# A change to a kernel

A Trainium2 kernel in raw Bass. Each change is traced through the code before it is run; then its result is given, and at the end why.

## The inputs

From the reference program:

~~~python
D_MODEL = 1024
BATCH = 1
SEQ = 512
DEPTH = 2
DEC_BATCH = 8
DEC_SEQ = 4
PAST_LEN = 4096
PAGE_SIZE = 128
N_EVEN = (DEPTH + 1) // 2
N_ODD = DEPTH // 2
N_VMIX = max(N_ODD - 1, 0)
MIX_A = D_MODEL // 2
H_A = 4
DV_A = MIX_A // H_A
DK_A = DV_A // 2
KA_DIM = H_A * DK_A
GK_RANK = 16
GK_NORM = 16.0
MIX_B = D_MODEL - MIX_A
H_B = 4
DV_B = MIX_B // H_B
N_B = 128
KB_DIM = H_B * N_B
SPLIT_SIZES = (KA_DIM, KA_DIM, MIX_A, MIX_A, GK_RANK, KB_DIM, KB_DIM, MIX_B, MIX_B)
IN_EVEN = sum(SPLIT_SIZES)
CHUNK = 64
LB_FLOOR = 1e-20
N_C = 64
H_C = D_MODEL // N_C
D_DECAY_LORA = 64
D_AAA_LORA = 64
D_MV_LORA = 32
D_GATE_LORA = 128
FFN_DIM = -(-8 * D_MODEL // (3 * 256)) * 256
PLE_DIM = 256
RMS_EPS = 1e-6
GN_EPS = 64e-5
kernel_name = 'gla_hgrn2_rwkv7_hybrid_step'
~~~

The reference program's inputs, by name, type and shape:

~~~text
x_prompt: float32 [1, 512, 1024]
x_sample: float32 [8, 4, 1024]
p_prompt: float32 [2, 1, 512, 256]
p_sample: float32 [2, 8, 4, 256]
state_gla: float32 [1, 8, 4, 64, 128]
state_hgrn: float32 [1, 8, 4, 128, 128]
state_rwkv: float32 [1, 8, 16, 64, 64]
state_shift: float32 [1, 8, 1024]
norm_mix: float32 [2, 1024]
norm_ffn: float32 [2, 1024]
norm_ple: float32 [2, 1024]
norm_final: float32 [1024]
w_in_even: float32 [1, 1024, 3600]
w_gk2: float32 [1, 16, 256]
b_gk: float32 [1, 256]
gla_norm: float32 [1, 128]
hgrn_gamma: float32 [1, 512]
hgrn_norm: float32 [1, 128]
w_out_even: float32 [1, 1024, 1024]
rw_mu: float32 [1, 6, 1024]
rw_wr: float32 [1, 1024, 1024]
rw_wk: float32 [1, 1024, 1024]
rw_wv: float32 [1, 1024, 1024]
rw_wo: float32 [1, 1024, 1024]
rw_w0: float32 [1, 1024]
rw_w1: float32 [1, 1024, 64]
rw_w2: float32 [1, 64, 1024]
rw_a0: float32 [1, 1024]
rw_a1: float32 [1, 1024, 64]
rw_a2: float32 [1, 64, 1024]
rw_v0: float32 [0, 1024]
rw_v1: float32 [0, 1024, 32]
rw_v2: float32 [0, 32, 1024]
rw_g1: float32 [1, 1024, 128]
rw_g2: float32 [1, 128, 1024]
rw_kk: float32 [1, 1024]
rw_ka: float32 [1, 1024]
rw_rk: float32 [1, 16, 64]
rw_lnw: float32 [1, 1024]
rw_lnb: float32 [1, 1024]
w_ffn_gate: float32 [2, 1024, 2816]
w_ffn_up: float32 [2, 1024, 2816]
w_ffn_down: float32 [2, 2816, 1024]
w_ple: float32 [2, 256, 1024]
w_ple_gate: float32 [2, 1024, 1024]
~~~

## The kernel

This version passes the check below. Parts that the changes do not touch are left out, as marked.

~~~python
from contextlib import ExitStack
import numpy as np
import concourse.bass as bass
from concourse import mybir
F32 = mybir.dt.float32
F32R = mybir.dt.float32r
ACT = mybir.ActivationFunctionType
ALU = mybir.AluOpType
ds = bass.ds
P = 128
D = 1024
KT = D // P
TP = 512
NB, ST = 8, 4
TS = NB * ST
T = TP + TS
# ... lines 17 to 28 left out
HC, NC = 16, 64
CO = 32
NCO = T // CO
# ... lines 32 to 35 left out
    def done(self, step):
        self.n += 1
        assert (self.name, step) not in self.seen, (self.name, step)
        self.seen[self.name, step] = self.n
        return self.sem, 1
# ... lines 41 to 44 left out
    def at(self, step):
        if self.known is not None:
            return self.sem, self.known[self.name, step]
        return self.sem, 1
# ... lines 49 to 61 left out
    for level in range(1, LEVELS + 1):
# ... lines 63 to 74 left out
    for level in range(1, 6):
# ... lines 76 to 85 left out
def trunk(nc, a, o, known, seen, stop=99):
    ctx = ExitStack()
    with ctx:
# ... lines 89 to 92 left out
        class Section:
            def __init__(self, name):
                def signal(by):
                    return Signal(sem(f"{name}_{by}"), f"{name}_{by}", seen, known)
# ... lines 97 to 100 left out
        xs = sb("x_split", [P, 2 * KT * T], F32R)
# ... lines 102 to 112 left out
        MIXC = 30016
        mix_byte = (nc.sbuf_base + 31) // 32 * 32
        mix = sb("mix", [P, MIXC])
        ps = ctx.enter_context(nc.psum_tensor("ps", [P, 8, 512], F32))
# ... lines 117 to 123 left out
        bank_free = [sem("banksA_read"), sem("banksB_read")]
# ... lines 125 to 133 left out
        X = (xh, xl)
# ... lines 135 to 163 left out
        used = {}
# ... lines 165 to 170 left out
        def each(eng, n, name, body, first=0):
# ... lines 172 to 214 left out
        def unit_products(pe, name, i, s, ready=None, freed=False):
# ... lines 216 to 219 left out
            pe.wait_ge(bank_free[s], use)
# ... lines 221 to 231 left out
        def pe_stage(pe, name, ready=None, freed=False):
# ... lines 233 to 236 left out
            first = 0
            if ready is not None:
                for s in range(len(units)):
                    unit_products(pe, name, 0, s, ready if s == 0 else None, freed and n == 1)
                first = 1
# ... lines 242 to 270 left out
        nrm = cols(38 * T, 2, T)
# ... lines 272 to 292 left out
        def act_embed(act):
            act.dma_start(ident[:, :], a["ident"][:, 0:P]).then_inc(x_in, 16)
            act.dma_start(xtok[:, 0:4, :], a["x_prompt"][0].rearrange("(a p) d -> p a d", p=P)).then_inc(x_in, 16)
            act.dma_start(xtok[0:TS, 4, :], a["x_sample"].rearrange("b t d -> (b t) d")).then_inc(x_in, 16)
# ... lines 297 to 378 left out
        def scaled(eng, signal, n, k):
# ... lines 380 to 383 left out
            if k >= 3:
                eng.wait_ge(*n.s.dve.at(f"l{k - 3}"))
            eng.tensor_tensor(n.y[:, k % 3, :], hT[:, k, :], n.rs, ALU.mult).then_inc(*signal.done(f"y{k}"))
# ... lines 387 to 438 left out
        def pe_even_in(pe):
# ... lines 440 to 442 left out
            for s in range(2):
                pe.wait_ge(bank_free[s], used["gk"][s])
            for j, (tt, half) in enumerate((t, k) for t in range(5) for k in range(2)):
                n = P if tt < 4 else TS
                if j >= 4:
                    pe.wait_ge(*E1.dve.at(f"vt{j - 4}"))
# ... lines 449 to 451 left out
                mm.then_inc(*E1.pe.done(f"vt{j}"))
            pe.wait_ge(bank_free[0], used["f_b"][0])
# ... lines 454 to 462 left out
        def act_even_in(act):
            act.dma_start(wgk2[0:16, :], a["w_gk2"][0]).then_inc(*E1.dma.loaded("wgk2"))
            decay = act_decay(act)
            for name, fn in (("v_a", None), ("i_b", None), ("gk", "gk"), ("f_b", None), ("k_a", None), ("q_a", None),
                             ("q_b", "q"), ("g_a", "g"), ("g_b", "g")):
                n, units = stages[name]
                for i in range(n):
                    for s in range(len(units)):
# ... lines 471 to 473 left out
                        if fn == "gk":
                            act.activation(two(lrT)[0:16], out2(s)[0:16], ACT.Copy).then_inc(bank_free[s], 1)
                        if fn == "q":
                            act.activation(two(qq[:, 2 + 2 * i + s, :]), out2(s), ACT.Silu).then_inc(bank_free[s], 1)
                        if fn == "g":
                            t = 2 * i + s + (4 if name == "g_b" else 0)
                            act.activation(two(gate[:, t, :]), out2(s), ACT.Silu).then_inc(bank_free[s], 1)
                        if fn == "g" or (name, i, s) == ("q_b", 1, 1):
                            next(decay, None)
        def dve_even_in(dve):
            decay = dve_decay(dve)
            for name, fn in (("v_a", 0), ("i_b", 4), ("gk", None), ("f_b", "f"), ("k_a", "k"), ("q_a", "qa"),
                             ("q_b", None), ("g_a", None), ("g_b", None)):
                n, units = stages[name]
                for i in range(n):
                    for s in range(len(units)):
# ... lines 490 to 492 left out
                        if fn in (0, 4):
                            t = fn + 2 * i + s
                            dve.tensor_copy(two(vT[:, t, :]), out2(s)).then_inc(bank_free[s], 1)
                        if fn == "f":
                            dve.tensor_copy(two(lg[:, 2 + 2 * i + s, :]), out2(s)).then_inc(bank_free[s], 1)
                        if fn == "k":
                            dve.tensor_copy(two(kk[:, s, :]), out2(s)).then_inc(bank_free[s], 1)
# ... lines 500 to 505 left out
                if name == "gk":
                    for j, (tt, half) in enumerate((t, k) for t in range(5) for k in range(2)):
                        nt = P if tt < 4 else TS
                        dve.wait_ge(*E1.pe.at(f"vt{j}"))
# ... lines 510 to 519 left out
        def dve_decay(dve):
# ... lines 521 to 530 left out
            dve.wait_ge(bank_free[0], used["k_a"][0])
            dve.wait_ge(bank_free[1], used["k_a"][1])
# ... lines 533 to 559 left out
            dve.wait_ge(*E2.act.at("kb"))
# ... lines 561 to 564 left out
            dve.wait_ge(bank_free[0], used["g_a"][0])
            dve.wait_ge(bank_free[1], used["g_a"][1])
# ... lines 567 to 573 left out
        def act_decay(act):
# ... lines 575 to 585 left out
            act.activation(kk[:, 2:6, :], kk[:, 2:6, :], ACT.Exp).then_inc(*E2.act.done("kb"))
# ... lines 587 to 619 left out
        def dve_scores(dve):
# ... lines 621 to 623 left out
            def factors(n):
                kt, level = steps[n]
# ... lines 626 to 632 left out
            def masked(j):
# ... lines 634 to 658 left out
                dve.tensor_tensor(mt[0:TS, 1, 0:96].rearrange("p (l t) -> p l t", l=3),
                                  ps[0:TS, b0 + 3, 256:352].rearrange("p (l t) -> p l t", l=3),
                                  lvmask[0:TS, 0:3, 0:TS], ALU.mult).then_inc(*E3.dve.done(f"s{h}"))
                dve.wait_ge(*E3.dve.at(f"s{h}"))
                dve.tensor_tensor(mt[0:TS, 1, 0:32], mt[0:TS, 1, 0:32], mt[0:TS, 1, 32:64], ALU.add).then_inc(
                    *E3.dve.done(f"s2{h}"))
                dve.wait_ge(*E3.dve.at(f"s2{h}"))
                dve.tensor_tensor(pT[0:TS, h, 4, 0:TS], mt[0:TS, 1, 0:32], mt[0:TS, 1, 64:96], ALU.add).then_inc(
                    *E3.dve.done(f"ps{h}"))
            done = 0
            for n in range(len(steps)):
                if n >= 1:
                    factors(n - 1)
                kt, level = steps[n]
# ... lines 673 to 697 left out
        def pe_scores(pe):
            for s in range(2):
                pe.wait_ge(bank_free[s], used["w_out"][s])
            pe.wait_ge(*E2.dve.at("qb"))
            pe.wait_ge(*E2.dve.at("kb3"))
            for j, (kt, h) in enumerate(jobs):
# ... lines 704 to 707 left out
                for level in range(LEVELS + 1):
                    left = kk[r0:r0 + dk, kt, :] if level == 0 else qk[r0:r0 + dk, level - 1, :]
                    right = qq[r0:r0 + dk, kt, :] if level == 0 else left
                    if level:
                        pe.wait_ge(*E3.dve.at(f"qk{steps.index((kt, level))}"))
# ... lines 713 to 724 left out
        def pe_chunks(pe):
            for j in range(KTILES):
# ... lines 727 to 734 left out
                pe.transpose(ps[0:TS, b0 + 1, 0:P], kk[:, j, TP:T], ident[:, :]).then_inc(*E4.pe.done(f"kt{j}"))
            pe.wait_ge(*E4.act.at(f"kt{KTILES - 1}"))
            pe.wait_ge(*E3.dve.at(f"qh{KTILES - 1}"))
            for c in range(NCE):
# ... lines 739 to 752 left out
                if c > 0:
                    even, odd = [0, 2], [1, 3]
                    for i, h in enumerate((even if r == 0 else odd) + [4, 5, 6, 7] + (odd if r == 0 else even)):
# ... lines 756 to 759 left out
                        mm = pe.matmul(ps[:, b0, h * CE:(h + 1) * CE], state[c % 2][r0:r0 + dk, kt, :],
                                       qq[r0:r0 + dk, kt, c * CE:(c + 1) * CE], start=False, stop=True,
                                       skip_group_check=True)
# ... lines 763 to 767 left out
            for kt in range(KTILES):
# ... lines 769 to 780 left out
                for h in heads_of[kt]:
# ... lines 782 to 786 left out
                    for b in range(NB):
                        mm = pe.matmul(ps[:, 3, h * TS + b * ST:h * TS + (b + 1) * ST], sst[kt][r0:r0 + dk, b, :],
                                       qq[r0:r0 + dk, kt, TP + b * ST:TP + (b + 1) * ST], start=False, stop=True,
                                       skip_group_check=True)
                    mm.then_inc(*E4.pe.done(f"so{h}"))
        def act_chunks(act):
            for j in range(KTILES):
# ... lines 794 to 799 left out
                act.activation(ktok[0:TS, 4, j * P:(j + 1) * P], ps[0:TS, b0 + 1, 0:P], ACT.Copy).then_inc(
# ... lines 801 to 813 left out
            act.activation(oT[:, :, TP:T], ps[:, 3, 0:8 * TS].rearrange("p (h t) -> p h t", h=8), ACT.Copy).then_inc(
# ... lines 815 to 839 left out
        def pool_chunks(pool):
# ... lines 841 to 846 left out
            def load(kt):
                parts = sample_state(("state_gla", "state_hgrn"), kt)
# ... lines 849 to 866 left out
        def masked_values(pool, h):
            if h >= 2:
                pool.wait_ge(*E4.pe.at(f"vx{h - 2}"))
            pool.tensor_tensor(vx[0:TS, h % 2, :, :],
                               vtok[0:TS, 4, h * DV:(h + 1) * DV].unsqueeze(1).to_broadcast([TS, NB, DV]),
                               batE[0:TS, :].unsqueeze(2).to_broadcast([TS, NB, DV]), ALU.mult).then_inc(
# ... lines 873 to 896 left out
        def head(act, h):
            act.wait_ge(*E5.dve.at(f"y{h}"))
            act.activation(xh[:, h, :], nrm[:, h % 2, :], ACT.Copy).then_inc(*E5.act.done(f"h{h}"))
# ... lines 900 to 927 left out
        def add_stage(name, ready, norm=None):
# ... lines 929 to 931 left out
            def act_part(act):
                def body(i, last):
                    for s in range(2):
                        act.wait_ge(mm_ok[s], used[name][s] + i + 1)
                        ahead(act_head, act, name, s, i, last)
                        if norm is not None:
                            act.wait_ge(bank_free[s], used[name][s] + i + 1)
                            square(act, norm, s, 2 * i + s)
                each(act, n, name, body)
            def dve_part(dve):
                if norm is not None:
                    clear_sum(dve, norm)
                def body(i, last):
                    for s in range(2):
                        dve.wait_ge(mm_ok[s], used[name][s] + i + 1)
                        h = hT[:, ds(2 * i + s, 1), :].rearrange("p one (h t) -> p (one h) t", h=2)
                        dve.tensor_tensor(h, h, out2(s), ALU.add).then_inc(bank_free[s], 1)
# ... lines 949 to 975 left out
        def tail_of(i):
# ... lines 977 to 981 left out
            def act_in(act):
# ... lines 983 to 987 left out
                act.dma_start(ptok[0:TS, 4, :], a["p_sample"][i].rearrange("b t d -> (b t) d")).then_inc(
# ... lines 989 to 1019 left out
            def up(half):
# ... lines 1021 to 1024 left out
                def act_part(act):
                    def body(j, last):
# ... lines 1027 to 1029 left out
                        act.activation(two(act_out), out2(0), ACT.Silu).then_inc(bank_free[0], 1)
                        act.wait_ge(bank_free[0], used[name][0] + j + 1)
# ... lines 1032 to 1037 left out
                def dve_part(dve):
                    def body(j, last):
                        ahead(dve_rest, dve, name, 0, j, last)
                        dve.wait_ge(bank_free[0], used[name][0] + j + 1)
# ... lines 1042 to 1045 left out
                        dve.sem_inc(bank_free[1], 1)
# ... lines 1047 to 1074 left out
            def act_ple(act):
                for j, it, s in tiles:
# ... lines 1077 to 1080 left out
                    act.activation(two(sig_out[:, s, :]), out2(s), ACT.Sigmoid).then_inc(bank_free[s], 1)
# ... lines 1082 to 1086 left out
            def dve_ple(dve):
                clear_sum(dve, norm_n)
                for j, it, s in tiles:
# ... lines 1090 to 1092 left out
                    dve.wait_ge(bank_free[s], used[name][s] + it + 1)
# ... lines 1094 to 1122 left out
        def pool_final(pool):
# ... lines 1124 to 1127 left out
            pool.dma_start(o["y_sample"].rearrange("b t d -> (b t) d"), ytok[0:TS, 4, :]).then_inc(out_sem, 16)
# ... lines 1129 to 1133 left out
        O1 = Section("odd_proj")
        O2 = Section("odd_quads")
        O3 = Section("odd_gate")
        kbF = mix[:, 0:8704].rearrange("p (i s t) -> p i s t", i=KT, s=2)
        qrF = mix[:, 8704:17408].rearrange("p (i s t) -> p i s t", i=KT, s=2)
        kb = mix[:, 0:8704].rearrange("p (i n s t) -> p i n s t", i=KT, n=NCO, s=2)
# ... lines 1140 to 1144 left out
        SC0 = 26112
# ... lines 1146 to 1160 left out
        quad = nc.alloc_sbuf_tensor_at("odd_quad", [P, 8704], F32, offset=xs_byte)
        vu = quad[:, 0:2048].rearrange("p (c g i v) -> p c g i v", c=2, g=2, i=KT)
        sc = quad[:, 4096:6144].rearrange("p (c g i t) -> p c g i t", c=2, g=2, i=KT)
        aT, xT, xx, bT, pp = (quad[:, 6144 + 512 * i:6144 + 512 * (i + 1)] for i in range(5))
        resetO = tab[:, 0:T]
        s16 = tab[0:HC, 0:T]
# ... lines 1167 to 1181 left out
        def act_mix2(act):
            act.wait_ge(*O0.pe.at(f"mix{KT - 1}"))
            act.activation(lw_.rearrange("p (h t) -> p h t", h=2), ps[0:64, 4:6, 0:TH], ACT.Tanh).then_inc(
                *O0.act.done("lw"))
            act.wait_ge(*O0.pe.at(f"mix{2 * KT - 1}"))
# ... lines 1187 to 1198 left out
        def dve_mix(dve):
# ... lines 1200 to 1206 left out
            for k in range(KT):
                x4 = xn[:, k, TP:T].rearrange("p (b t) -> p b t", t=ST)
# ... lines 1209 to 1217 left out
            for m, name in ((1, "lw"), (4, "la")):
                for k in range(KT):
                    j = (0 if m == 1 else KT) + k
                    if j >= 2:
                        dve.wait_ge(*O0.pe.at(f"mix{j - 2}"))
# ... lines 1223 to 1227 left out
            for i in range(KT):
# ... lines 1229 to 1232 left out
                dve.tensor_tensor_scan(qrF[:, i, 1, :], resetO, t, 0.0, ALU.mult, ALU.add).then_inc(
# ... lines 1234 to 1238 left out
        def pe_mix(pe):
            pe.wait_ge(*O0.dma.at("all"))
            pe.wait_ge(*norm_o.s.act.at("ln"))
            for m, w in enumerate((w1, a1)):
                for k in range(KT):
                    j = m * KT + k
                    pe.wait_ge(*O0.dve.at(f"mix{j}"))
# ... lines 1246 to 1248 left out
                    mm.then_inc(*O0.pe.done(f"mix{j}"))
            for s in range(2):
                pe.wait_ge(bank_free[s], used["rw_r"][s])
# ... lines 1252 to 1272 left out
        def mixed(dve, name, k):
# ... lines 1274 to 1277 left out
            else:
                dve.wait_ge(*O0.pe.at(f"mix{2 * KT - 1}"))
# ... lines 1280 to 1312 left out
        def plain(eng_split, name):
            def run(eng):
                for i, s, t, last in units_of(name):
                    eng.wait_ge(mm_ok[s], used[name][s] + i + 1)
# ... lines 1317 to 1324 left out
        def act_r(act):
            for i, s, t, last in units_of("rw_r"):
# ... lines 1327 to 1330 left out
                act.activation(two(kbF[:, t, 1, :]), out2(s), ACT.Copy).then_inc(bank_free[s], 1)
        def act_k(act):
            for i, s, t, last in units_of("rw_k"):
# ... lines 1334 to 1346 left out
                act.activation(e2, qrF[:, t, 1, :], ACT.Exp, scale=-1.0).then_inc(*O1.act.done(f"e2{t}"))
                act.activation(qrF[:, t, 1, :], qrF[:, t, 1, :], ACT.Exp)
                act.activation(qrF[:, t, 0, :], qrF[:, t, 0, :], ACT.Exp).then_inc(*O1.act.done(f"e{t}"))
                act.wait_ge(*O1.dve.at(f"be{t}"))
                act.activation(kb[:, t, :, 0, :], chunked(t2), ACT.Copy).then_inc(*O1.act.done(f"k0{t}"))
        def act_v(act):
            for i, s, t, last in units_of("rw_v"):
                act.wait_ge(mm_ok[s], used["rw_v"][s] + i + 1)
                ahead(act_head, act, "rw_v", s, i, last)
                if t == 1:
                    act.wait_ge(*O1.dve.at("n16"))
# ... lines 1358 to 1363 stand in the diff
                if t == 0:
                    pe.wait_ge(*O0.act.at(f"a{KT - 1}"))
                else:
                    k_sums(pe, t - 1)
# ... lines 1368 to 1383 stand in the diff
            if t == 0:
                pe.wait_ge(*O1.act.at("rs"))
                pe.wait_ge(*O1.dma.at("spread"))
            if t >= 3:
                pe.wait_ge(*O1.dve.at(f"nm{t - 3}"))
            pe.matmul(ps[:, 4 + t % 3, :], spread_n[:, t * P:(t + 1) * P], n16[:, 0:TP], start=True, stop=True).then_inc(
                *O1.pe.done(f"sp{t}"))
        def pool_spread(pool):
            pool.wait_ge(*O1.dve.at(f"end{KT - 1}"))
            pool.wait_ge(*O1.act.at(f"k0{KT - 1}"))
            pool.dma_start(spread_n, a["head_spread"]).then_inc(*O1.dma.loaded("spread"))
# ... lines 1395 to 1406 left out
        def dve_k(dve):
            for i, s, t, last in units_of("rw_k"):
# ... lines 1409 to 1423 left out
                dve.sem_inc(bank_free[s], 1)
# ... lines 1425 to 1439 left out
                dve.tensor_tensor(qrF[:, t, 0, :], t1, qrF[:, t, 0, :], ALU.mult)
                dve.wait_ge(*O1.dve.at(f"be{t}"))
                dve.tensor_tensor(kb[:, t, :, 1, :], chunked(t1), chunked(e2), ALU.mult).then_inc(*O1.dve.done(f"end{t}"))
            dve.wait_ge(*O1.pe.at(f"s{KT - 1}"))
            dve.tensor_scalar(two(n16), ps[0:HC, 4:6, 0:TH], 1e-24, None, ALU.max).then_inc(*O1.dve.done("n16"))
            dve.tensor_copy(two(s16), ps[0:HC, 6:8, 0:TH]).then_inc(*O1.dve.done("s16"))
        def act_g1(act):
            for i, s, t, last in units_of("rw_g1"):
                act.wait_ge(mm_ok[s], used["rw_g1"][s] + i + 1)
                ahead(act_head, act, "rw_g1", s, i, last)
                act.activation(two(gs), out2(s), ACT.Sigmoid).then_inc(bank_free[s], 1)
        def dve_v(dve):
            for i, s, t, last in units_of("rw_v"):
                dve.wait_ge(mm_ok[s], used["rw_v"][s] + i + 1)
                ahead(dve_rest, dve, "rw_v", s, i, last)
# ... lines 1455 to 1468 stand in the diff
            factors = ps[:, 4 + t % 3, :].rearrange("p (n t) -> p n t", t=CO)
            dve.tensor_tensor(kb[:, t, 0:NCO - 1, 1, :], kb[:, t, 0:NCO - 1, 1, :], factors, ALU.mult).then_inc(
                *O1.dve.done(f"nm{t}"))
        odd_parts = [
            dict(scalar=act_mix),
            norm_part(norm_o),
            dict(tensor=pe_mix, scalar=act_mix2, vector=dve_mix, gpsimd=pool_shift),
            dict(tensor=lambda e: pe_stage(e, "rw_r", x_ready("rw_r"), freed=True),
                 scalar=lambda e: (act_x(e, "rw_r"), act_r(e)), vector=lambda e: (dve_x(e, "rw_r"), dve_r(e))),
            dict(tensor=pe_k, scalar=act_k, vector=dve_k),
            dict(scalar=act_v, vector=dve_v, gpsimd=pool_spread),
        ]
        QUADS = TP // P
        slot_in = [sem("state_in_even"), sem("state_in_odd")]
        slot_out = [sem("state_out_even"), sem("state_out_odd")]
        id32 = mix[:, SC0 + 3072:SC0 + 3072 + CO]
        g2, spread = mix[:, 21760:21760 + D], mix[0:HC, 21760 + D:21760 + 2 * D]
        heads2 = [(g, i) for i in range(KT) for g in range(2)]
        def quad_shape(q):
            return (list(range(4)), P, 2, P) if q < QUADS else ([0], 64, 1, TS)
        def spots(q):
            js, _, ncp, _ = quad_shape(q)
            return [(2 * par + g, cp, g, i) for cp in range(ncp) for i in range(KT) for par in range(min(2, len(js)))
                    for g in range(2)]
        def level_count(q):
            return 5 if q < QUADS else 2
        def blocks(ap, q):
            js, pr, ncp, _ = quad_shape(q)
            return ap[0:pr, 0:256 * ncp].rearrange("p (c t) -> p c t", t=CO)
        def at_block(ap, tile, cp, i):
            c = (cp * KT + i) * CO
            return ap[32 * tile:32 * tile + 32, c:c + CO]
        vus = [vu, mix[:, 21760:23808].rearrange("p (c g i v) -> p c g i v", c=2, g=2, i=KT)]
        scs = [sc, quad[:, 2048:4096].rearrange("p (c g i t) -> p c g i t", c=2, g=2, i=KT)]
        xTs = [xT, mix[:, 23808:24320]]
        kb_by_token = mix[:, 0:8704].rearrange("p (i n c) -> p i n c", i=KT, n=NCO)
        kb_sample = mix[:, 24320:25344].rearrange("p (i g c) -> p i g c", i=KT, g=2)
        read_by = {}
        def key_rows(q, cp, i, g):
            return kb_by_token[:, i, 4 * q + 2 * cp + g, :] if q < QUADS else kb_sample[:, i, g, :]
# ... lines 1509 to 1527 stand in the diff
        def taken(by, q, kind, x):
            return (O2.act if by == "act" else O2.dve).at(part_name(q, kind, x))
# ... lines 1530 to 1539 stand in the diff
                if kind == "sc":
                    cp, g = x
                    for i in range(KT):
                        for par in range(min(2, len(js))):
                            n = 4 * q + 2 * cp + par
                            mm = pe.matmul(out[64 * par:64 * par + 64, i * 64:(i + 1) * 64],
# ... lines 1546 to 1551 stand in the diff
                    n = 4 * q + 2 * (x // 2)
                    for i in range(4):
                        mm = pe.transpose(out[0:pr, i * P:(i + 1) * P], kb[:, 4 * (x % 2) + i, n:n + (pr // 64), :, :],
                                          ident[:, :])
                elif kind == "P":
                    pe.wait_ge(*O2.dve.at(f"b{q}{x}"))
                    for tile, cp, g, i in spots(q):
                        mm = pe.matmul(at_block(out, tile, cp, i), at_block(bT, tile, cp, i), at_block(xx, tile, cp, i),
                                       start=True, stop=True)
                elif kind == "X":
                    pe.wait_ge(*O2.act.at(f"P{q}{x}"))
                    for tile, cp, g, i in spots(q):
                        mm = pe.matmul(at_block(out, tile, cp, i), at_block(pp, tile, cp, i),
                                       at_block(xTs[q % 2], tile, cp, i), start=True, stop=True)
                elif kind == "st":
# ... lines 1567 to 1570 left out
                else:
                    pe.wait_ge(*O2.act.at("st6"))
                    pe.wait_ge(*O2.dve.at("st7"))
                    for b in range(NB):
                        for i in range(KT):
                            for g in range(2):
                                r = slice(64 * g, 64 * g + 64)
                                o2 = out[r, i * 64:(i + 1) * 64].rearrange("p (s t) -> p s t", s=2)
                                mm = pe.matmul(o2[:, :, b * ST:(b + 1) * ST], hs[r, i, b, :],
                                               qr[r, i, NCO - 1, :, b * ST:(b + 1) * ST], start=True, stop=True)
                mm.then_inc(*O2.pe.done(part_name(q, kind, x)))
                read_by[bank] = lambda by=by, q=q, kind=kind, x=x: taken(by, q, kind, x)
                yield
        def act_prepare(act, q):
            js, pr, ncp, nt = quad_shape(q)
            for kind, x, by, bank in parts_of(q):
                if by == "act":
                    name = part_name(q, kind, x)
                    act.wait_ge(*O2.pe.at(name))
                    if kind == "vt":
                        for j in js:
                            act.activation(
                                vus[q % 2][64 * (j % 2):64 * (j % 2) + 32, j // 2, :, 0:4, :].rearrange("p g i v -> p i g v"),
                                ps[32 * j:32 * j + 32, bank, :].rearrange("p (i g v) -> p i g v", i=4, g=2),
                                ACT.Copy).then_inc(*O2.act.done(name if j == js[-1] else f"vt{q}_{j}"))
                    elif kind == "kt":
                        half = slice(4 * (x % 2), 4 * (x % 2) + 4)
                        n = 4 * q + 2 * (x // 2)
                        dst = kb_by_token[0:pr, half, n:n + 2, :] if q < QUADS else kb_sample[0:pr, half, :, :]
                        act.activation(dst, ps[0:pr, bank, :].rearrange("p (i g c) -> p i g c", i=4, g=2),
                                       ACT.Copy).then_inc(*O2.act.done(name))
                    elif kind == "P":
                        act.activation(pp[0:pr, 0:256 * ncp], ps[0:pr, bank, 0:256 * ncp], ACT.Copy).then_inc(
                            *O2.act.done(name))
                    else:
                        act.activation(hs[:, :, x, :], ps[:, bank, :].rearrange("p (i v) -> p i v", i=KT),
                                       ACT.Copy).then_inc(*O2.act.done(name))
                yield
        def dve_prepare(dve, q):
            js, pr, ncp, nt = quad_shape(q)
            nb = 8 * ncp
            xTq = xTs[q % 2]
            def halving(level):
                return lvO[0:pr, level - 1, :].unsqueeze(1).to_broadcast([pr, nb, CO])
            if q == 0:
                for k in range(4):
                    r = slice(32 * k, 32 * k + 32)
                    mm = dve.tensor_copy(id32[r, :], ident[r, r])
                mm.then_inc(*O2.dve.done("id32"))
                dve.wait_ge(*O2.dve.at("id32"))
            for kind, x, by, bank in parts_of(q):
                if by == "dve":
                    name = part_name(q, kind, x)
                    dve.wait_ge(*O2.pe.at(name))
                    if kind == "sc":
                        dve.tensor_tensor(scs[q % 2][0:pr, x[0], x[1], :, :],
                                          ps[0:pr, bank, :].rearrange("p (i t) -> p i t", i=KT),
                                          scm[0:pr, q // QUADS, :].unsqueeze(1).to_broadcast([pr, KT, 64]),
                                          ALU.mult).then_inc(*O2.dve.done(name))
                        if x == (ncp - 1, 1):
# ... lines 1631 to 1637 left out
                            mm.then_inc(*O2.dve.done(f"aT{q}"))
                            dve.wait_ge(*O2.dve.at(f"aT{q}"))
                            dve.tensor_tensor(blocks(bT, q), blocks(aT, q), halving(1), ALU.mult).then_inc(
                                *O2.dve.done(f"b{q}1"))
                            dve.wait_ge(*O2.dve.at(f"b{q}1"))
                            dve.tensor_tensor(blocks(xTq, q), id32[0:pr].unsqueeze(1).to_broadcast([pr, nb, CO]),
                                              blocks(bT, q), ALU.subtract).then_inc(*O2.dve.done(f"X{q}1"))
                            next_level(dve, q, 2)
                    elif kind == "vt":
                        for j in js:
                            dve.tensor_copy(
                                vus[q % 2][64 * (j % 2):64 * (j % 2) + 32, j // 2, :, 4:8, :].rearrange("p g i v -> p i g v"),
                                ps[32 * j:32 * j + 32, bank, :].rearrange("p (i g v) -> p i g v", i=4, g=2)).then_inc(
                                *O2.dve.done(name if j == js[-1] else f"vt{q}_{j}"))
                    elif kind == "X":
                        dve.tensor_tensor(xTq[0:pr, 0:32 * nb], xTq[0:pr, 0:32 * nb], ps[0:pr, bank, 0:32 * nb],
                                          ALU.subtract).then_inc(*O2.dve.done(name))
                        if x < level_count(q):
                            next_level(dve, q, x + 1)
                    elif kind == "st":
                        dve.tensor_copy(hs[:, :, x, :], ps[:, bank, :].rearrange("p (i v) -> p i v", i=KT)).then_inc(
                            *O2.dve.done(name))
                    else:
                        dve.tensor_copy(rts, ps[:, bank, :].rearrange("p (i s t) -> p i s t", i=KT, s=2)).then_inc(
                            *O2.dve.done(name))
                yield
        def next_level(dve, q, level):
            _, pr, ncp, _ = quad_shape(q)
            dve.wait_ge(*O2.dve.at(f"X{q}{level - 1}"))
            dve.transpose(xx[0:pr, 0:256 * ncp], xTs[q % 2][0:pr, 0:256 * ncp])
            dve.tensor_tensor(blocks(bT, q), blocks(aT, q),
                              lvO[0:pr, level - 1, :].unsqueeze(1).to_broadcast([pr, 8 * ncp, CO]), ALU.mult).then_inc(
                *O2.dve.done(f"b{q}{level}"))
        def go_on(preparation, n):
            for _ in range(n):
                next(preparation, None)
        def pe_chunk(pe, q, j, preparation):
            n, cp, par = 4 * q + j, j // 2, j % 2
            vu, sc, xT = vus[q % 2], scs[q % 2], xTs[q % 2]
            if j == 0:
                pe.wait_ge(*O2.act.at(f"kt{q}{2 * quad_shape(q)[2] - 1}"))
                pe.wait_ge(*O2.dve.at(f"X{q}{level_count(q)}"))
                pe.wait_ge(*O2.dve.at(f"vt{q}1"))
            rb, sample = 64 * par, q == QUADS
            for i in range(KT):
                for g in range(2):
                    mm = pe.matmul(ps[rb + 32 * g:rb + 32 * g + 32, 2 + g, i * NC:(i + 1) * NC],
                                   sc[rb:rb + 32, cp, g, i, 0:CO], vu[rb:rb + 32, cp, g, i, :],
                                   start=i == 0, stop=False, skip_group_check=True)
# ... lines 1687 to 1727 left out
            for i in range(KT):
                for g in range(2):
                    mm = pe.matmul(ps[64 * g:64 * g + 64, 6, i * CO:(i + 1) * CO], vu[r, cp, g, i, :],
                                   sc[r, cp, g, i, CO:2 * CO], start=n == 0 and i == 0, stop=True,
                                   skip_group_check=True)
            mm.then_inc(*O2.pe.done(f"o{n}"))
            go_on(preparation, 2)
        def act_chunks_odd(act, q, preparation):
            vu = vus[q % 2]
# ... lines 1737 to 1751 left out
        def dve_chunks_odd(dve, q, preparation):
            vu = vus[q % 2]
# ... lines 1754 to 1777 left out
        def pool_states(pool):
            pool.wait_ge(*O1.pe.at("sps"))
            pool.wait_ge(*O1.dve.at("s16"))
# ... lines 1781 to 1805 left out
        def dve_new_states(dve):
            dve.wait_ge(*O2.act.at(f"U{4 * QUADS}"))
            dve.wait_ge(*O2.dve.at(f"U{4 * QUADS}"))
# ... lines 1809 to 1829 left out
        def state_rows(eng, signal, b):
            half = 0 if signal is O2.act else 1
            eng.wait_ge(*O2.pe.at(f"so{b}"))
            if b >= 2:
                eng.wait_ge(slot_out[b % 2], 16 * (b // 2))
            elif half == 0:
                eng.wait_ge(*O2.pe.at(f"st{NB - 2 + b}"))
            dst = lio[64 * (b % 2):64 * (b % 2) + 64, half * 512:half * 512 + 512]
            src = ps[0:64, 2 + 2 * (b % 2) + half, :]
            if half == 0:
                eng.activation(dst, src, ACT.Copy).then_inc(*signal.done(f"so{b}"))
            else:
                eng.tensor_copy(dst, src).then_inc(*signal.done(f"so{b}"))
        def pool_out(pool):
            pool.wait_ge(*O2.pe.at(f"o{4 * QUADS - 1}"))
            pool.dma_start(g2, a["rw_g2"][0]).then_inc(*O3.dma.loaded("g2"))
            pool.dma_start(spread, a["head_spread"]).then_inc(*O3.dma.loaded("all"))
            for b in range(NB + 1):
                pool.wait_ge(*O2.act.at(f"so{b}"))
                pool.wait_ge(*O2.dve.at(f"so{b}"))
                dst = o["rwkv_sample"][0, b] if b < NB else o["rwkv_prompt"][0, 0]
                pool.dma_start(dst.rearrange("h v k -> v h k"),
                               lio[64 * (b % 2):64 * (b % 2) + 64, :].rearrange("p (h k) -> p h k", h=HC)).then_inc(
# ... lines 1853 to 1858 left out
        def act_ogate(act):
            act.wait_ge(*O2.pe.at(f"so{NB}"))
            act.wait_ge(*O2.act.at(f"o{4 * QUADS}"))
            def outputs(i):
                if i >= 2:
                    act.wait_ge(*O3.dve.at(f"xc{i - 2}"))
                act.activation(ot[:, i % 2, :], qrF[:, i, 0, :], ACT.Copy).then_inc(*O3.act.done(f"o{i}"))
            outputs(0)
            act.wait_ge(*O3.dma.at("all"))
            act.wait_ge(*O1.dve.at("s16"))
# ... lines 1869 to 1969 left out
            if k == 0:
                pe.wait_ge(*O3.dve.at(f"y{KT - 1}"))
            pe.wait_ge(*O3.dve.at(f"l{k}"))
        out_odd = add_stage("rw_o", o_ready, norm_f1)
        def states_out(eng):
# ... lines 1975 to 1982 stand in the diff
                go_on(preparation, len(parts_of(QUADS - 1)))
# ... lines 1984 to 1992 stand in the diff
            dict(tensor=pe_ogate, scalar=act_ogate, vector=dve_ogate),
            dict(tensor=out_odd[0], scalar=lambda e: (out_odd[1](e), states_out(e)), vector=out_odd[2]),
        ]
        OUTS = 2 + 5
        tail_parts = [tail_of(0), tail_of(1)]
        todo = [
            dict(sync=lambda e: [sp_stage(e, n) for n in order[:order.index("rw_r")]]),
            dict(vector=first_counts),
            dict(tensor=pe_embed, scalar=act_embed, vector=dve_embed),
            dict(scalar=lambda e: [act_head(e, "v_a", s, 0) for s in range(2)],
                 vector=lambda e: [dve_rest(e, "v_a", s, 0) for s in range(2)]),
            norm_part(norm0),
            dict(tensor=pe_even_in, scalar=act_even_in, vector=dve_even_in),
            dict(tensor=pe_scores, scalar=act_scores, vector=dve_scores, gpsimd=pool_scores),
            dict(tensor=pe_chunks, scalar=act_chunks, vector=dve_chunks, gpsimd=pool_chunks),
            dict(tensor=pe_gate, scalar=act_gate, vector=dve_gate),
            dict(tensor=out_even[0], scalar=out_even[1], vector=out_even[2]),
            dict(scalar=act_hgrn_out),
# ... lines 2011 to 2074 left out
~~~

## The check

Each version is built for the chip and then run in the instruction-level simulator with its race detector on. The run must end, and the outputs must be finite and agree with the reference within bounds. A version can fail by a data race, a semaphore race, a deadlock, NaN or inf, wrong values, a read of memory that it has not written, or a refusal by the build. The simulator fills memory that was never written with NaN and refuses most reads of bytes that still belong to an earlier tile.

## Change 1, to the kernel above

~~~diff
--- before.py
+++ after.py
@@ -1358,6 +1358,9 @@
                     act.activation(n16, n16, ACT.Ln, scale=float(2.0 ** 17)).then_inc(*O1.act.done("ln"))
                     act.wait_ge(*O1.act.at("ln"))
                     act.activation(n16, n16, ACT.Exp, scale=-0.5, bias=bias17[0:HC]).then_inc(*O1.act.done("rs"))
+                if t == 0:
+                    early["act"] = act_prepare(act, 0)
+                go_on(early["act"], parts_after.get(t, 0))
         def pe_k(pe):
             for i, s, t, last in units_of("rw_k"):
                 unit_products(pe, "rw_k", i, s, x_ready("rw_k") if t == 0 else None, t == KT - 1)
@@ -1368,16 +1371,20 @@
             pe_stage(pe, "rw_g1", x_ready("rw_g1"), freed=True)
             unit_products(pe, "rw_v", 0, 0, x_ready("rw_v"))
             k_sums(pe, KT - 1)
+            early["pe"] = pe_prepare(pe, 0)
             for i, s, t, last in units_of("rw_v")[1:]:
                 unit_products(pe, "rw_v", i, s)
-                if t >= 2:
-                    spread_norm(pe, t - 2)
-            for t in range(KT - 2, KT):
-                spread_norm(pe, t)
-            for t in range(KT):
-                mm = pe.matmul(ps[:, 7, t * TS:(t + 1) * TS], spread_n[:, t * P:(t + 1) * P], n16[:, TP:T],
-                               start=t == 0, stop=t == KT - 1, skip_group_check=True)
-            mm.then_inc(*O1.pe.done("sps"))
+                for tile in spread_after.get(t, ()):
+                    spread_norm(pe, tile)
+                if t == 4:
+                    for tile in range(KT):
+                        mm = pe.matmul(ps[:, 7, tile * TS:(tile + 1) * TS], spread_n[:, tile * P:(tile + 1) * P],
+                                       n16[:, TP:T], start=tile == 0, stop=tile == KT - 1, skip_group_check=True)
+                    mm.then_inc(*O1.pe.done("sps"))
+                go_on(early["pe"], parts_after.get(t, 0))
+        early = {}
+        spread_after = {2: (0, 1, 2), 3: (3, 4, 5), 4: (6, 7)}
+        parts_after = {5: 2, 6: 2, 7: 1}
         n16 = e1[0:HC, :]
         spread_n = mix[0:HC, SC0 + 2 * T:SC0 + 2 * T + D]
         def spread_norm(pe, t):
@@ -1455,14 +1462,17 @@
                 if t == 0:
                     dve.wait_ge(*O1.dve.at(f"rw_vl{KT - 1}"))
                 dve.tensor_copy(two(vF[:, t, :]), out2(s)).then_inc(bank_free[s], 1)
-                if t >= 2:
-                    normed(dve, t - 2)
-            for t in range(KT - 2, KT):
-                normed(dve, t)
-            dve.wait_ge(*O1.pe.at("sps"))
-            tails = ps[:, 7, 0:KT * TS].rearrange("p (i t) -> p i t", i=KT)
-            dve.tensor_tensor(qrF[:, :, 0, TP:T], qrF[:, :, 0, TP:T], tails, ALU.mult)
-            dve.tensor_tensor(kb[:, :, NCO - 1, 1, :], kb[:, :, NCO - 1, 1, :], tails, ALU.mult).then_inc(*O1.dve.done("nrm"))
+                if t == 0:
+                    early["dve"] = dve_prepare(dve, 0)
+                for tile in spread_after.get(t, ()):
+                    normed(dve, tile)
+                if t == 4:
+                    dve.wait_ge(*O1.pe.at("sps"))
+                    tails = ps[:, 7, 0:KT * TS].rearrange("p (i t) -> p i t", i=KT)
+                    dve.tensor_tensor(qrF[:, :, 0, TP:T], qrF[:, :, 0, TP:T], tails, ALU.mult)
+                    dve.tensor_tensor(kb[:, :, NCO - 1, 1, :], kb[:, :, NCO - 1, 1, :], tails, ALU.mult).then_inc(
+                        *O1.dve.done("nrm"))
+                go_on(early["dve"], parts_after.get(t, 0))
         def normed(dve, t):
             dve.wait_ge(*O1.pe.at(f"sp{t}"))
             dve.tensor_tensor(qrF[:, t, 0, 0:TP], qrF[:, t, 0, 0:TP], ps[:, 4 + t % 3, :], ALU.mult)
@@ -1509,19 +1519,25 @@
         def parts_of(q):
             ncp = quad_shape(q)[2]
             parts = [("sc", (cp, g), "dve") for cp in range(ncp) for g in range(2)]
-            parts += [("vt", 0, "act"), ("vt", 1, "dve")]
-            keys = [("kt", j, "act") for j in range(2 * ncp)]
-            for level in range(2, level_count(q) + 1):
-                parts.append(("P", level, "act"))
-                parts += keys[0:1]
-                parts.append(("X", level, "dve"))
-                parts += keys[1:2]
-                keys = keys[2:]
+            vt = [("vt", 0, "act"), ("vt", 1, "dve")]
+            kt = [("kt", j, "act") for j in range(2 * ncp)]
+            levels = [[("P", level, "act"), ("X", level, "dve")] for level in range(2, level_count(q) + 1)]
+            if q == 0:
+                parts += levels[0] + vt
+                for j, pair in enumerate(levels[1:]):
+                    parts += [pair[0], kt[j], pair[1]]
+                parts += kt[len(levels) - 1:]
+            elif q < QUADS:
+                (p2, x2), (p3, x3), (p4, x4), (p5, x5) = levels
+                parts += vt + [p2, kt[0], x2, kt[1], p3, kt[2], x3, kt[3], p4, x4, None, p5, None, x5]
+            else:
+                parts += vt + [levels[0][0], kt[0], levels[0][1], kt[1]]
             if q >= 3:
                 parts += [("st", b, "dve" if b % 2 else "act") for b in range(4 * q - 12, 4 * q - 8)]
             if q == QUADS:
                 parts.append(("rts", 0, "dve"))
-            return [(kind, x, by, k % 2) for k, (kind, x, by) in enumerate(parts)]
+            first = 6 if q == 0 else 0
+            return [(*part, first + k % 2) if part else (None, 0, None, 0) for k, part in enumerate(parts)]
         def part_name(q, kind, x):
             return {"sc": lambda: f"sc{q}{x[0]}{x[1]}", "st": lambda: f"st{x}", "rts": lambda: "rts"}.get(
                 kind, lambda: f"{kind}{q}{x}")()
@@ -1530,10 +1546,12 @@
         def pe_prepare(pe, q):
             js, pr, ncp, nt = quad_shape(q)
             if q == 0:
-                for s in range(2):
-                    pe.wait_ge(bank_free[s], used["rw_o"][s])
                 pe.wait_ge(*O1.dve.at("nrm"))
+                pe.wait_ge(*O1.dve.at("s16"))
             for kind, x, by, bank in parts_of(q):
+                if kind is None:
+                    yield
+                    continue
                 if bank in read_by:
                     pe.wait_ge(*read_by[bank]())
                 out = ps[:, bank, :]
@@ -1546,6 +1564,9 @@
                                            kb[64 * g:64 * g + 64, i, n, :, :], qr[64 * g:64 * g + 64, i, n, :, :],
                                            start=True, stop=True)
                 elif kind == "vt":
+                    if q == 0:
+                        for s in range(2):
+                            pe.wait_ge(bank_free[s], used["rw_o"][s])
                     for i in range(4):
                         mm = pe.transpose(out[0:nt, i * P:(i + 1) * P], vF[:, 4 * x + i, q * P:q * P + nt], ident[:, :])
                 elif kind == "kt":
@@ -1975,8 +1996,8 @@
             eng.wait_ge(slot_out[0], 16 * (NB // 2 + 1))
             eng.wait_ge(slot_out[1], 16 * (NB // 2))
         odd_late = [dict(gpsimd=pool_states)]
-        def all_quads(eng, prepare, chunks):
-            go_on(prepare(eng, 0), len(parts_of(0)))
+        def all_quads(eng, name, prepare, chunks):
+            go_on(early[name], len(parts_of(0)))
             for q in range(QUADS + 1):
                 preparation = prepare(eng, q + 1) if q < QUADS else iter(())
                 chunks(eng, q, preparation)
@@ -1984,9 +2005,9 @@
         def pe_chunks_odd(pe, q, preparation):
             for j in quad_shape(q)[0]:
                 pe_chunk(pe, q, j, preparation)
-        odd_late += [dict(tensor=lambda e: all_quads(e, pe_prepare, pe_chunks_odd),
-                          scalar=lambda e: all_quads(e, act_prepare, act_chunks_odd),
-                          vector=lambda e: all_quads(e, dve_prepare, dve_chunks_odd))]
+        odd_late += [dict(tensor=lambda e: all_quads(e, "pe", pe_prepare, pe_chunks_odd),
+                          scalar=lambda e: all_quads(e, "act", act_prepare, act_chunks_odd),
+                          vector=lambda e: all_quads(e, "dve", dve_prepare, dve_chunks_odd))]
         odd_late += [
             dict(tensor=pe_new_states, scalar=lambda e: [state_rows(e, O2.act, b) for b in range(NB + 1)],
                  vector=dve_new_states, gpsimd=pool_out),
~~~

### Trace

1. Hunks in order.
 - `act_v`: creates `early["act"]` at t=0; advances it by `parts_after` {5: 2, 6: 2, 7: 1}.
 - `pe_k`: `spread_norm` tiles now run after t=2, 3 and 4 (banks 4 to 6). The `sps` products (bank 7) follow t=4. Quad 0 parts follow t=5, 6 and 7.
 - `dve_v`: `normed` and `nrm` move to the same trips; quad 0 parts advance.
 - `parts_of`: new order, `None` entries, banks 6/7 for q=0.
 - `pe_prepare`: the `rw_o` bank_free waits move to the `vt` parts; an `s16` wait is added; `None` yields.
 - `all_quads`: finishes the stored generators; the names are passed as strings.

2. Part list for q=0. Four `sc`, then P2, X2, vt0, vt1, then P3 kt0 X3, P4 kt1 X4, P5 kt2 X5, then kt3: 18 parts. With `first + k % 2` the sc parts use 6, 7, 6, 7 and P2 uses 6. Five parts run early: sc00 and sc01 after t=5, sc10 and sc11 after t=6, P2 after t=7. For q=1..3 all four levels unpack. Its `None` entries carry no kind, PE continues past them, and in `act_prepare` and `dve_prepare` `by` is 0, so neither branch matches. All three generators yield once per part.

3. Spread rotation. After t=2, PE issues tiles 0, 1, 2 into banks 4, 5, 6. Is bank 6 still being read by `dve.tensor_copy(two(s16), ps[0:HC, 6:8, 0:TH])`? The `rs` wait covers only `n16`, which precedes `s16`. However, the unit t=2 waits `bank_free[0]` for the copy of t=0, which DVE issues after `s16`; the Trainium skill's matmul page describes VectorE's queue as a strict FIFO, and it has MATMULs in program order. Tile 3 waits `nm0`, which DVE gives in trip 2; tile 7 after t=4 waits `nm4`, given in trip 3. `sps` uses bank 7 behind the same `bank_free` wait. No cycle appears here.

4. Banks 6 and 7 at the handover. Tile 5 was the last spread in bank 6, and the sample tails were in bank 7. `pe.wait_ge(*O1.dve.at("nrm"))` comes after both reads, so sc00 and sc01 may write there. Later parts wait through `read_by`. `pe_chunk` writes bank 6 at j=0 only after `kt03`, `X05` and `vt01`, the last readers on ACT and DVE. Quad 1 then starts on banks 0 and 1 without a `read_by` entry, but quad 0's vt already waited both `rw_o` counts. These hold.

5. Operands of sc00. It reads `kb` and `qr` of blocks 0 and 1. `nrm` follows all `normed` calls. The ACT halves (`k0{t}` and the Exp results) precede `rs` on ACT, and PE waited `rs` before tile 0. The operands are final.

6. Possible deadlock. P2 on PE after t=7 waits `b02`. DVE produces it through `next_level(dve, q, 2)` in its sc11 step, trip 6, which needs only PE's sc11, issued after unit t=6. DVE does not need unit t=7 first. ACT's early steps are empty for sc and wait P02 in trip 7. The early sequence makes progress.

7. Destinations of the early evacuations. DVE at trip 5 runs `dve.tensor_tensor(scs[q % 2][0:pr, x[0], x[1], :, :], ...)`. For q=0 `scs[0]` is `sc = quad[:, 4096:6144]`, and `quad = nc.alloc_sbuf_tensor_at("odd_quad", [P, 8704], F32, offset=xs_byte)`. What else occupies those bytes? `xs = sb("x_split", [P, 2 * KT * T], F32R)` has 2·8·544 = 8704 elements of 4 bytes, the same size, and the offset bears its name. `X = (xh, xl)` are its split halves: `head` writes `xh[:, h, :]`, and `x_ready("rw_v")` is awaited only in unit 0 of `rw_v`.

8. Is `xs` still in use at trip 5? Each `rw_v` unit produces one output tile t from all eight input tiles, so every unit reads the split input again. The body of `unit_products` is left out, but waiting `x_ready` only at the first unit means that X stays valid for the whole stage. PE order now is: unit 5, sc00, sc01, unit 6, sc10, sc11, unit 7, P2.

9. Order between DVE's write and unit 6. DVE waits `O2.pe.at("sc000")` and then writes the first 512 columns of `quad[:, 4096:6144]`. That signal is given before PE issues unit 6. Unit 6's waits are on weights and `bank_free[0]` for t=4; neither holds DVE back, since DVE reaches its sc step without waiting on `mm_ok` for t=6. So the write to `x_split` and the matmul reads of units 6 and 7 are unordered. If `xh` is elements 0 to 4351 and `xl` the rest, columns 4096 to 6143 hit xh tile 7 and xl tiles 0 to 3; in any layout they are x_split bytes.

10. The same at trip 6. sc10 and sc11 write further columns of `sc`. The `aT`, `bT`, `xT` and `xx` writes go to quad 6144 to 8192, while PE may be in unit 7. ACT's `pp` comes only after P2, behind unit 7 on PE, and is in order.

11. What the old code had. `pe_prepare` waited `for s in range(2): pe.wait_ge(bank_free[s], used["rw_o"][s])` before any sc product. That count is reached only after the last `rw_v` copies, hence after every x_split read. The wait now stands only before vt. It protects banks 0 to 3 and `vF`, and `vu` at quad 0 to 2047, but not `sc` or the solver tiles. `nrm`, now given at t=4, no longer implies that units 5 to 7 are done.

12. Remaining places. `id32` goes to mix 29184 to 29215, beyond `spread_n` (27200 to 28223); other temporaries there are left out. `pool_states` still waits `sps` and `s16`. New operands are the old kinds: PE writes PSUM, DVE and ACT read it.

13. Weighing. The bank rotation and the generator split hold. The moved `rw_o` wait leaves DVE writes into `odd_quad` unordered against the remaining `rw_v` matmuls reading `x_split` at the same address. The missing order exists on every schedule, so the race detector should report it; corrupted values of v would be the consequence. The residual doubt is the unprinted definition of `xs_byte` and the unprinted body of `unit_products`. The forecast is a data race in SBUF.

Verdict before the run: it fails with a data race (chance of passing: 13 in 100).

### Result

The version failed with a data race.

~~~text
RaceCondition: Single-core race (core 0)
WRITE(odd_quad_55) without proper synchronization with prior op READ(x_split) which is PE instruction #7570, but this WRITE is only synchronized with PE instructions through #7551.
Prior Instruction I-6647 :  PE Matmult out=[dt.float32@ps_set:[[4096, 128], [1, 272]]] in=[dt.float32r@x_split_set+4352:[[8704, 128], [1, 272]], dt.float32r@w_head_set:[[2816, 128], [1, 128]]] start_tensor_calc=False stop_tensor_calc=False tile_size=(128, 128) tile_position=(0, 0) 
Current Instruction I-17571 : DVE TensorTensor wait:S[odd_quads_pe]>=1 out=[dt.float32@odd_quad_55_set+4096:[[8704, 128], [1, 512]]] in=[dt.float32@ps_set+3072:[[4096, 128], [1, 512]], dt.float32@tables_set+832:[[1104, 128], [0, 8], [1, 64]]] op=AluOpType.mult  update:S[odd_quads_dve]++1
~~~

## Trying a fix

Step 9 found it: DVE I-17571 writes `odd_quad` 4096 to 4607, known ordered only through PE #7551, while PE #7570 (I-6647) reads `x_split`. DVE must first wait for unit 7's `mm_ok`; PE may then run only sc00 and sc01 ahead, having two banks.

~~~diff
--- before.py
+++ after.py
@@ -1385,5 +1385,5 @@
         early = {}
         spread_after = {2: (0, 1, 2), 3: (3, 4, 5), 4: (6, 7)}
-        parts_after = {5: 2, 6: 2, 7: 1}
+        parts_after = {5: 2, 7: 3}
         n16 = e1[0:HC, :]
         spread_n = mix[0:HC, SC0 + 2 * T:SC0 + 2 * T + D]
@@ -1473,5 +1473,6 @@
                     dve.tensor_tensor(kb[:, :, NCO - 1, 1, :], kb[:, :, NCO - 1, 1, :], tails, ALU.mult).then_inc(
                         *O1.dve.done("nrm"))
-                go_on(early["dve"], parts_after.get(t, 0))
+                if t == KT - 1:
+                    go_on(early["dve"], sum(parts_after.values()))
         def normed(dve, t):
             dve.wait_ge(*O1.pe.at(f"sp{t}"))
~~~

At t=7 DVE has waited `mm_ok` for every `rw_v` unit, so its `odd_quad` writes follow all reads of `x_split`. PE fills banks 6 and 7 after unit 5 and waits for their readers only after unit 7, so no cycle forms. ACT's P2 still follows. The main residual risk is `pool_states`: its wait on the earlier `sps` may release transfers too soon, and their destinations are not printed. Chance of passing: 80 in 100.

The patched version passed the check.

The run confirms that holding DVE's quad 0 steps behind unit 7's wait cures the fault. It tests neither hunk alone, and the patched version was not run on a chip. "DVE must first wait" holds only while `sc` or one of the solver tiles that DVE's early steps write (`aT`, `bT`, `xT`, `xx`) stays in `quad`; other storage for all of them would also do. The patch gives up DVE's early evacuations and puts sc10 and sc11 behind unit 7. The worry over `pool_states` was a guess at left-out lines; no race showed there.

## Why change 1 failed

The rule that decides the case is from the Trainium skill's architecture overview: engines run in parallel, and only semaphores order them. Two tensor names over the same bytes do not change that.

Before the change two waits in `pe_prepare` kept quad 0 behind the last `rw_v` unit. One was for `rw_o`'s `bank_free` counts. The other was for `nrm`, which DVE then gave only after its last trip. PE's own order did the same: `all_quads` called `pe_prepare` after the `rw_v` units, so the first `sc` signal already followed every read of `x_split`. The change put that signal ahead of units 6 and 7, so DVE's wait for it no longer covers them.

A chip could be harmed: the matmul may read scores instead of split input. That is not run.

The trace in hindsight. Steps 7, 8, 9 and 11 decided it, and they hold. The message settles the doubt of step 13 about `xs_byte`, and it shows that PE still reads the split input after the first `sc` signal. The result does not test the bank rotation of steps 3 and 4 by itself, but the patched version keeps it and passes. Step 10's further DVE writes into `quad` belong to the same fault, and the patched version puts them behind unit 7 as well. One detail of step 2 is false: a `None` entry unpacks as `(None, 0, None, 0)`, so `by` is `None`, and it is `x` and the bank that are 0. Neither branch matches all the same, so its conclusion stands.

To carry over. When work is started earlier, or a wait before it is moved, list every buffer that the early parts write, including scratch, and look for another tensor over the same bytes whose accesses the old program order or that wait had kept ahead.
